# A change to a kernel

A Trainium2 kernel in raw Bass. Each change is traced through the code before it is run; then its result is given, and at the end why.

## The inputs

From the reference program:

~~~python
D_MODEL = 1024
BATCH = 1
SEQ = 256
DEPTH = 2
N_META = 16
GRID_W = 64
GLA_HEADS = 4
GLA_DK = 64
GLA_DV = 128
GLA_KEY = GLA_HEADS * GLA_DK
GLA_VAL = GLA_HEADS * GLA_DV
GLA_RANK = 16
GLA_TAU = 16.0
CHUNK = 64
ATT_HEADS = 8
ATT_KV_HEADS = 2
HEAD_DIM = 64
ATT_Q = ATT_HEADS * HEAD_DIM
ATT_KV = ATT_KV_HEADS * HEAD_DIM
Q_BLOCK = 128
ROPE_THETA = 10000.0
D_FF = 2816
EPS = 1e-6
IN_SIZES = (GLA_KEY, GLA_KEY, GLA_VAL, GLA_VAL, GLA_RANK, GLA_RANK,
            ATT_Q, ATT_KV, ATT_KV, D_MODEL, D_MODEL)
D_IN = sum(IN_SIZES)
SPLIT_POINTS = tuple(int(s) for s in np.cumsum(IN_SIZES)[:-1])
N_MIXERS = 2
N_CONV_LAYERS = (DEPTH + N_MIXERS - 1) // N_MIXERS
N_ATTN_LAYERS = DEPTH // N_MIXERS
CONV_WIDTH = 3
N_HEADS = 16
KV_LATENT = 128
N_IDX_HEADS = 8
IDX_DIM = 64
TOPK_MAX = 256
ATTN_IN_WIDTH = N_HEADS * KV_LATENT + KV_LATENT + N_IDX_HEADS * IDX_DIM + IDX_DIM + N_IDX_HEADS
N_BUCKETS = 32
MAX_DISTANCE = 128
N_GROUPS = 8
EXPERTS_PER_GROUP = 8
LN_EPS = 1e-5
def setup_inputs(seed=0):
    out = dict(first_inputs(seed))
    for name, value in second_inputs(seed + 1).items():
        if name != "x":
            out[name + "_2"] = value
    return out
def setup_inputs(seed=0):
    import zlib
    import numpy as np
    out = dict(_drawn_inputs(seed))
    spreads = {}
    factors = {'gla_gn': 3.408,
     'q_norm': 8.0,
     'k_norm': 8.0,
     'b_merge': 7.234,
     'kv_norm_g_2': 8.0,
     'kidx_ln_g_2': 6.977,
     'kidx_ln_b_2': 8.0,
     'router_bg_2': 8.0,
     'router_be_2': 8.0}
    for name, (base, spread) in spreads.items():
        noise = np.random.default_rng([zlib.crc32(name.encode()), seed]).standard_normal(out[name].shape)
        drawn = base * np.exp(spread * noise) if base else spread * noise
        out[name] = __import__('jax').numpy.asarray(drawn.astype(out[name].dtype))
    for name, factor in factors.items():
        out[name] = (out[name] * factor).astype(out[name].dtype)
    return out
~~~

## The kernel

This version passes the check below. Parts that the changes do not touch are left out, as marked.

~~~python
from contextlib import ExitStack
import numpy as np
import concourse.bass as bass
from concourse import mybir
ALU = mybir.AluOpType
ACT = mybir.ActivationFunctionType
AX = mybir.AxisListType
F32 = mybir.dt.float32
F32R = mybir.dt.float32r
I32 = mybir.dt.int32
P = 128
D = 1024
KD = D // P
SEQ, META = 256, 16
T = SEQ + META
TILES = [(0, 128), (128, 128), (256, 16)]
FF = 2816
NF = FF // P
# ... lines 19 to 29 left out
MORE = 16
NBLK = NE + MORE
GROUP = 4
NG0, NG = NE // GROUP, NBLK // GROUP
# ... lines 34 to 39 stand in the diff
    def __init__(self):
        self.at, self.n = {}, 0
    def add(self, name, n):
        self.at[name] = (self.n, n)
        self.n += n
    def __call__(self, buf, name, rows=P):
        a, n = self.at[name]
        return buf[0:rows, a:a + n]
def const_layout():
    c = Layout()
    for name, n in (("mean_d", 128), ("eps_rms", 1), ("eps_ln", 1), ("ident", 128), ("ones", 128), ("mean128", 128),
                    ("mean64", 128), ("swap", 128), ("before", 128), ("sum4", 32), ("low", 64), ("high", 64),
                    ("cos", T), ("sin", T), ("cosq", T), ("sinq", T), ("restart", T),
                    ("causal", 512), ("future", 512), ("onehot", 384), ("rev8", 8), ("steps8", 8), ("iota", 128),
                    ("row32", 1), ("one", 64), ("blocks", MORE), ("first", NE), ("late", NE), ("groups", 4)):
# ... lines 55 to 124 left out
        self.w13, self.w2, self.sel, self.g_full, self.xg, self.up, self.hs, self.t = w13, w2, sel, g_full, xg, up, hs, t
        self.sg, self.ht, self.y, self.ys, self.put, self.added, self.ps, self.ss = sg, ht, y, ys, put, added, ps, ss
class Steps:
    def __init__(self, eng, own):
        self.eng, self.own, self.sent, self.seen, self.last = eng, own, {}, {}, None
    def done(self, ins, sem=None):
        sem = sem or self.own
        self.sent[sem] = self.sent.get(sem, 0) + 1
        ins.then_inc(sem, 1)
        self.last = (sem, self.sent[sem])
    def settle(self):
        self.eng.wait_ge(*self.last)
    def need(self, sem, k=1):
        self.seen[sem] = self.seen.get(sem, 0) + k
        self.eng.wait_ge(sem, self.seen[sem])
def weight_plan(w):
    plan = []
    def rows(src, a=None, b=None):
        v = src.rearrange("(k p) n -> p k n", p=P)
        return v if a is None else v[:, :, a:b]
# ... lines 145 to 154 left out
    def ffn(l, j):
        for g in range(NF // 2):
            def up(buf, g=g):
# ... lines 158 to 175 left out
        def query(buf, wi=wi):
# ... lines 177 to 184 left out
        def by_pair(buf, src=w["w_pb"][l]):
# ... lines 186 to 202 left out
    for c in range(4):
        def view(buf, c=c):
            v = buf[:, :].rearrange("p (k n) -> p k n", k=NH2)
            return [(v, rows(w["attn_w_out_2"][0], 256 * c, 256 * c + 256))]
        plan.append((("d_out", c), view))
    plan.append((("moe", 1), None))
    return plan
def chunk_plan(plan):
    chunks = []
    def add(label, view, k, cols):
# ... lines 213 to 219 stand in the diff
                        "p (m k n) -> p m k n", m=2, k=KD)[:, m, :, ft * P:(ft + 1) * P], KD, P)
        elif kind == "down":
            for dt in range(2):
                add(label, lambda buf, dt=dt: buf[:, 0:11 * 256].rearrange(
                    "p (k n) -> p k n", k=11)[:, :, dt * P:(dt + 1) * P], 11, P)
        elif kind == "conv":
            for q in (1, 2, 0):
                add(label, lambda buf, q=q: buf[:, 0:KD * 384].rearrange(
                    "p (k n) -> p k n", k=KD)[:, :, q * P:(q + 1) * P], KD, P)
        elif kind == "pa":
            for x in (("pb", label[1]), label):
                for kk in range(4):
                    add(x, lambda buf, kk=kk: buf[:, 0:SLOT].rearrange(
                        "p (k n) -> p k n", k=4)[:, :, kk * 2 * P:(kk + 1) * 2 * P], 4, 2 * P)
        elif kind in ("out", "convout", "d_q"):
            for m in range(4):
                add(label, lambda buf, m=m: buf[:, 0:SLOT].rearrange(
                    "p (k n) -> p k n", k=KD)[:, :, m * P:(m + 1) * P], KD, P)
        elif kind == "d_out":
            for m in range(2):
                for h in range(2):
                    add(label, lambda buf, m=m, h=h: buf[:, 0:SLOT].rearrange(
                        "p (k n) -> p k n", k=NH2)[:, KD * h:KD * h + KD, m * P:(m + 1) * P], KD, P)
    return chunks
STEPS = 26
QUARTERS_FIRST = 8
# ... lines 246 to 251 stand in the diff
STATE_STEPS = (7, 8, 9, 10)
OUT_STEPS = (12, 14, 16, 18)
MEAN_STEP = 24
GATE_BANKS, WOVEN_BANK = (5, 6), 7
# ... lines 256 to 259 left out
def build_model(nc, w, cst_dram, small_dram, h0_dram, table_dram, out_dram):
    CL, SL = const_layout(), small_layout()
    with ExitStack() as ctx:
# ... lines 263 to 268 left out
        def rounded(view):
            return bass.AP(tensor=twins[view.tensor.name], offset=view.offset, ap=view.ap)
        def part(view):
            return rounded(view).bitcast(F32)
        def sem(name):
            return ctx.enter_context(nc.semaphore(name))
        CST, SM = sb("CST", [P, CL.n]), sb("SM", [P, SL.n])
        H = sb("H", [P, KD, T])
        XN = sb("XN", [P, KD, T], twin=True)
        SQ = sb("SQ", [P, KD, T], twin=True)
# ... lines 279 to 281 left out
        RING_B = [sb(f"wring{i}", [P, SLOT], twin=True) for i in range(RING)]
        RING_B.append(sb("wring3", [P, HIGHS * CHUNK], twin=True))
        ARENA = sb("ARENA", [P, ARENA_N], twin=True)
        bank = [ctx.enter_context(nc.psum_tensor(f"bank{i}", [P, 512], F32)) for i in range(8)]
        X2, R2 = H[:, :, 0:SEQ], XN[:, :, 0:SEQ]
        def const(name, rows=P):
            return CL(CST, name, rows)
        def small(name, rows=P):
            return SL(SM, name, rows)
        class Arena:
            def __init__(self, start=0):
                self.n = start
            def __call__(self, *shape):
                n = int(np.prod(shape))
                v = ARENA[:, self.n:self.n + n]
                self.n += n
                assert self.n <= ARENA_N, self.n
                names = "abcd"[:len(shape)]
                kw = {names[i]: shape[i] for i in range(1, len(shape))}
                return v.rearrange(f"p ({' '.join(names)}) -> p {' '.join(names)}", **kw) if kw else v
        bank_full = {e: [sem(f"bank{b}_full_{e}") for b in range(8)] for e in ("act", "dve")}
        bank_free = {e: [sem(f"bank{b}_free_{e}") for b in range(8)] for e in ("act", "dve")}
        act_step, dve_step = sem("act_step"), sem("dve_step")
# ... lines 305 to 310 stand in the diff
        h_loaded, norm_loaded, small_loaded = sem("h_loaded"), sem("norm_constants_loaded"), sem("smalls_loaded")
        first_gate = sem("first_gate_weights_loaded")
        cst_loaded = sem("constants_loaded")
# ... lines 314 to 319 left out
        xn_ready = sem("xn_ready")
        gate_scaled, silu_ready = sem("gate_scaled"), sem("silu_ready")
        hid_ready = sem("hid_ready")
        a2d, a2p = sem("act_result_for_dve"), sem("act_result_for_pe")
        d2a, d2p = sem("dve_result_for_act"), sem("dve_result_for_pe")
# ... lines 325 to 332 left out
        for l in range(2):
            M.append(MoeSignals(
                w13=[sem(f"moe{l}_w13_ready{i}") for i in range(GROUP)],
                w2=[sem(f"moe{l}_w2_ready{i}") for i in range(GROUP)],
                **{k: sem(f"moe{l}_{name}") for k, name in (
                    ("sel", "select_ready"), ("g_full", "gather_full"), ("xg", "gathered"), ("up", "up_full"),
# ... lines 339 to 343 left out
        where, count, owner, n = {}, [0] * RING, [None] * RING, 0
        for label, view in plan:
            if view is None:
                where[label] = (0, 0, owner + [before_it])
                n, owner = 0, [None] * RING
                continue
            s = n % RING
            n += 1
            count[s] += 16 * (len(view(RING_B[s])) - (label == ("up", 0, 0, 0)))
# ... lines 353 to 358 stand in the diff
            high = RING_B[RING][:, at:at + k * n].rearrange("p (k n) -> p k n", k=k)
            return view(RING_B[where[label][0]]), high
        chunk_use = {}
        last_use = {}
        squared = {}
        a = Arena()
        HID, SG = a(NF, T), a(2, T)
        HIDH = Arena(a.n)(NF, T)
        SSR = Arena(a.n + NF * T)(2, T)
# ... lines 368 to 387 stand in the diff
        CK, CKN, CKT, KX, KN2, WI = a(SEQ), a(SEQ), a(2, P), a(SEQ), a(SEQ), a(2, 8)
        QI, Q2, O2 = a(4, SEQ), a(NH2, SEQ), a(NH2, SEQ)
        MSK = a(2, SEQ)
        SC, WK = Arena(a.n)(2, SEQ), Arena(a.n + 2 * SEQ)(2, SEQ)
# ... lines 392 to 394 left out
        a = Arena()
# ... lines 396 to 413 left out
        def _(pe):
            st = Steps(pe, None)
            held = {}
            def claim(b):
                if b in held:
                    st.need(bank_free[held.pop(b)][b])
            def products(b, reader, freer, groups):
                claim(b)
                for g in groups:
                    if g is None:
                        st.done(ins, rows_done)
                        st.settle()
                        continue
                    for i, (o, l, r) in enumerate(g):
                        ins = nc.tensor.matmul(o, l, r, start=(i == 0), stop=(i == len(g) - 1))
                st.done(ins, bank_full[reader][b])
                if freer:
                    held[b] = freer
            def turns(b, reader, freer, items):
                claim(b)
                for o, i in items:
                    n = i.shape[0]
                    ins = nc.tensor.transpose(o, i, const("ident", n)[:, 0:n])
                st.done(ins, bank_full[reader][b])
                if freer:
                    held[b] = freer
            def slot(label):
                s, ready, _ = where[label]
                pe.wait_ge(w_ready[s], ready)
                return RING_B[s]
            def used(label):
                last_use[label] = st.last
            progress = {"chunk": 0}
            def split_sum(o, tiles, start=True, stop=True, before=None, cols=slice(0, P), again=False):
                if not again:
# ... lines 449 to 455 stand in the diff
                    for j, (a_, x) in enumerate(((low, xh), (high, xl), (high, xh))):
                        ins = nc.tensor.matmul(o, rounded(a_[:, k, cols]), rounded(x),
                                               start=(start and k == 0 and j == 0),
                                               stop=(stop and k == len(tiles) - 1 and j == 2))
                return ins
            def chunk_done(ins, s):
# ... lines 462 to 472 stand in the diff
                return [x[:, k, 0:n] for k in range(KD)]
            def pairs(high, low, n, m=T):
                return [(high[:, k, 0:m], low[:, k, 0:m]) for k in range(n)]
            def column_means(b, wgt, tiles, reader, first=0):
                if first == 0:
                    claim(b)
                for k, x in enumerate(tiles, first):
                    st.need(sq_ready)
                    ins = nc.tensor.matmul(bank[b][:, 0:x.shape[1]], const(wgt), x, start=(k == 0), stop=(k == KD - 1))
                if k == KD - 1:
                    st.done(ins, bank_full[reader][b])
            def rms_norm(squares=SQ, n=T):
                column_means(7, "mean_d", rows(squares, n), "act")
            def layer_norm(b, order=range(KD)):
                claim(b)
# ... lines 488 to 494 left out
            def ffn(l, j):
                n = SEQ if (l, j) == (1, 1) else T
                tiles = pairs(SQ, XN, KD, n)
# ... lines 498 to 511 left out
                tiles = pairs(HIDH, HID, NF, n)
                for c in range(4):
                    for h in range(2):
                        for dt in range(2):
                            b = (4 if c % 2 == 0 else 0) + dt
                            if h == 0:
                                claim(b)
                            ins = split_sum(bank[b][:, 0:n], tiles[h * 11:h * 11 + 11], start=(h == 0), stop=(h == 1),
                                            before=(lambda f: st.need(hid_ready)) if (c, dt) == (0, 0) else None)
                            if h == 1:
                                chunk_done(ins, bank_full["dve"][b])
                                held[b] = "dve"
                            else:
                                chunk_done(ins, half_used)
                        if c > 0 and h == 0 and (l, j) != (0, 1):
# ... lines 527 to 590 stand in the diff
                units = [(h, t) for h in range(8) for t in range(3)]
                def scores(n):
                    h, t = units[n]
                    a_, nt = TILES[t]
                    hp = 64 * (h % 2)
                    products(n % 2, "dve", "dve",
                             [[(bank[n % 2][0:nt, 0:T], QR[hp:hp + 64, h // 2, a_:a_ + nt],
                                QR[hp:hp + 64, 4, :])]])
                def turn_rows(n):
                    h, t = units[n]
                    nt = TILES[t][1]
                    st.need(d2p)
                    turns(2 + n % 2, "dve", None,
                          [(bank[2 + n % 2][0:nk, kt * P:kt * P + nt], PR[0:nt, n % 3, c:c + nk])
                           for kt, (c, nk) in enumerate(TILES)])
                def values(n):
                    h, t = units[n]
                    a_, nt = TILES[t]
# ... lines 609 to 622 left out
                def keys_turned(t):
                    c, nt = TILES[t]
# ... lines 625 to 638 left out
                def meta_scores():
                    def one(d, h):
# ... lines 641 to 731 left out
                tiles = pairs(GAH, GA, KD)
# ... lines 733 to 759 left out
            def attention():
# ... lines 761 to 838 left out
                tiles = pairs(O2H, O2, NH2, SEQ)
# ... lines 840 to 846 left out
            def experts(l):
# ... lines 848 to 917 left out
                def group(i):
                    peeled = isinstance(i, int)
                    gather(i)
                    for u in range(GROUP):
# ... lines 922 to 929 left out
                        ins.then_inc(m.up, 1)
# ... lines 931 to 966 left out
        def _(act):
            st = Steps(act, act_step)
            A = nc.scalar.activation
            def mark(s):
                st.settle()
                st.done(act.nop(), s)
            def copy(out, b, view, s=None):
                st.need(bank_full["act"][b])
                st.done(A(out, view, ACT.Copy), s or bank_free["act"][b])
            progress = {"chunk": 0}
            def high_part():
                c = progress["chunk"]
                progress["chunk"] += 1
                s, ready, _ = where[chunks[c][0]]
                if c == 0:
                    act.wait_ge(first_gate, 16)
                else:
                    act.wait_ge(w_ready[s], ready)
                if c >= HIGHS:
                    act.wait_ge(*chunk_use[c - HIGHS])
                w_, high = chunk_views(c)
                st.done(A(rounded(high), w_, ACT.Copy), wh_ready)
# ... lines 989 to 1002 left out
            def deviation(out, b, eps, n, s):
                st.need(bank_full["act"][b])
                st.done(A(out, bank[b][:, 0:n], ACT.Sqrt, bias=const(eps)), s)
# ... lines 1006 to 1070 left out
            def gate_tile(l, g):
                b, at = GATE_BANKS[g % 2], l * 16 + g
                st.need(bank_full["act"][b])
                st.done(A((GA, GB)[g // 8][:, g % 8, :], bank[b][:, 0:T], ACT.Tanh, scale=0.5,
                          bias=small("bmerge")[:, at:at + 1]), bank_free["act"][b])
            def mixer(l):
                rms_norm()
# ... lines 1078 to 1108 stand in the diff
                A(QD[:, 1], GT[:, 2:4, :], ACT.Exp)
                A(KI[:, 1], GT[:, 2:4, :], ACT.Exp, scale=-1.0)
                A(KE[:, 0], EL[:, 0:2, :], ACT.Exp)
                A(KE[:, 1], KE[:, 1], ACT.Exp)
                st.done(A(DEC, BC[:, :, 63:256:64], ACT.Exp), a2d)
                if l == 0:
# ... lines 1115 to 1120 stand in the diff
                        h, t = units[n]
                        nt = TILES[t][1]
                        st.need(d2a)
                        st.done(A(PR[0:nt, n % 3, :], bank[n % 2][0:nt, 0:T], ACT.Exp,
                                  bias=ST1[0:nt, n % 8, 0:1], accum_out=ST1[0:nt, n % 8, 1:2]), a2d)
                    if 2 <= n < STEPS and units[n - 2][1] == 2 and units[n - 2][0] % 2 == 1:
                        hp = units[n - 2][0] // 2
                        b = 4
                        st.need(bank_full["act"][b])
                        st.done(A(BT[:, hp, :], bank[b][:, 0:T], ACT.Copy))
                        st.done(A(rounded(BTH[:, hp, :]), bank[b][:, 0:T], ACT.Copy), bank_free["act"][b])
                        mark(o_made)
# ... lines 1133 to 1144 stand in the diff
                mark(bank_free["act"][0])
                for i in range(15):
                    if 4 <= i < 8:
                        for k in (2 * i - 8, 2 * i - 7):
                            st.need(y_sum)
                            st.done(A(rounded(GAH[:, k, :]), bank[2 + k % 4][:, 0:T], ACT.Copy), y_high)
                    high_part()
# ... lines 1152 to 1170 left out
            def attention():
# ... lines 1172 to 1195 left out
                for n in range(len(units) + 3):
                    if n < len(units):
# ... lines 1198 to 1200 left out
                        st.done(A(PR2[:, n % 3, 0:ns], LG2[:, n % 2, 0:ns], ACT.Exp,
                                  scale=-1.0, bias=ST2[:, n % 8, 1:2], accum_out=ST2[:, n % 8, 2:3]), a2d)
# ... lines 1203 to 1215 left out
            def experts(l):
# ... lines 1217 to 1224 left out
                def rows_out(b):
                    act.wait_ge(m.y, b + 1)
                    atleast(act, m.added, b)
                    A(YS[:, :], DOWN[:, :], ACT.Copy).then_inc(m.ys, 1)
                def group(i):
                    peeled = isinstance(i, int)
                    for u in range(GROUP):
                        b = GROUP * i + u
                        act.wait_ge(m.up, b + 1)
                        atleast(act, m.t, b)
                        A(HS[:, :], UP[:, :], ACT.Copy).then_inc(m.hs, 1)
# ... lines 1236 to 1261 left out
        def _(dve):
# ... lines 1263 to 1265 left out
            def mark(s):
                st.settle()
                st.done(dve.nop(), s)
            def then(ins, s=None):
                st.done(ins, s)
                st.settle()
# ... lines 1272 to 1286 left out
            def normed(gain, at, out, s, n=T):
                st.need(std_ready)
                then(v.reciprocal(RS[:, 0:n], RS[:, 0:n]))
                for k in range(KD):
                    st.done(STT(out[:, k, 0:n], H[:, k, 0:n], small(gain)[:, at + k:at + k + 1], RS[:, 0:n],
                                ALU.mult, ALU.mult), s)
            def layer_norm(b, gain, bias, i):
                st.need(bank_full["dve"][b])
                for k in range(KD):
                    st.done(TT(R2[:, k, :], R2[:, k, :], bank[b][:, 0:SEQ], ALU.subtract), d2a)
                mark(bank_free["dve"][b])
                st.need(std_ready)
                then(v.reciprocal(RS[:, 0:SEQ], RS[:, 0:SEQ]))
                for k in range(KD + 1):
                    if k < KD:
                        st.done(TT(R2[:, k, :], R2[:, k, :], RS[:, 0:SEQ], ALU.mult))
                        scaled = st.last
                    if k > 0:
                        at = i * KD + k - 1
                        dve.wait_ge(*before)
                        st.done(TS(X2[:, k - 1, :], R2[:, k - 1, :], small(gain)[:, at:at + 1],
                                   small(bias)[:, at:at + 1], ALU.mult, ALU.add), x_tile)
                    before = scaled
            def sum_from(b, k):
# ... lines 1311 to 1316 stand in the diff
                            part(SQ[:, k, :]), ALU.mult, ALU.subtract), xn_ready)
            def ffn(l, j):
                if (l, j) == (0, 0):
# ... lines 1320 to 1324 left out
                for f in range(NF):
# ... lines 1326 to 1332 left out
                    then(TT(rounded(HIDH[:, f, 0:n]), SSR[:, f % 2, 0:n], bank[pair + 1][:, 0:n], ALU.mult),
                         bank_free["dve"][pair + 1])
                    st.done(TT(rounded(HID[:, f, 0:n]), HID[:, f, 0:n], part(HIDH[:, f, 0:n]), ALU.subtract), hid_ready)
                for c in range(4):
                    for dt in range(2):
                        b, k = (4 if c % 2 == 0 else 0) + dt, 2 * c + dt
                        st.need(bank_full["dve"][b])
                        st.done(STT(H[:, k, 0:n], bank[b][:, 0:n], 0.5, H[:, k, 0:n], ALU.mult, ALU.add), h_tile)
                        mark(bank_free["dve"][b])
# ... lines 1342 to 1397 stand in the diff
                    if n < len(units):
                        nt, s = TILES[units[n][1]][1], n % 8
                        st.need(bank_full["dve"][n % 2])
                        st.done(v.tensor_reduce(ST1[0:nt, s, 0:1], bank[n % 2][0:nt, 0:T], AX.X, ALU.max,
                                                negate=True), d2a)
                    if 1 <= n <= len(units):
                        m = n - 1
                        nt, s = TILES[units[m][1]][1], m % 8
                        st.need(a2d)
                        then(v.reciprocal(ST1[0:nt, s, 2:3], ST1[0:nt, s, 1:2]), bank_free["dve"][m % 2])
                        st.done(TS(PR[0:nt, m % 3, :], PR[0:nt, m % 3, :], ST1[0:nt, s, 2:3], None, ALU.mult), d2p)
                    if n >= 2:
                        m = n - 2
                        nt, b = TILES[units[m][1]][1], 2 + m % 2
# ... lines 1412 to 1415 left out
                    if n - 1 in KEY_STEPS:
                        t = KEY_STEPS.index(n - 1)
                        nt = TILES[t][1]
# ... lines 1419 to 1435 left out
                    if n - 1 in STATE_STEPS:
# ... lines 1437 to 1439 left out
                        for q in range(2):
# ... lines 1441 to 1446 left out
                            for tile in range(2):
                                cs = slice(tile * P, tile * P + P)
                                st.done(STT(ST[:, d, s, cs], ST[:, d, s - 1, cs], DEC[:, 2 * d + tile, c:c + 1],
                                            src[:, cs], ALU.mult, ALU.add),
                                        bank_free["dve"][WOVEN_BANK] if q == 1 and tile == 1 else None)
                            st.settle()
                    if n - 1 in OUT_STEPS:
# ... lines 1454 to 1459 stand in the diff
                    for i in range(2):
                        b, k = 2 + 2 * (kk % 2) + i, 2 * kk + i
                        st.need(bank_full["dve"][b])
                        st.done(STT(GB[:, k, :], GB[:, k, :], 1.0, bank[b][:, 0:T], ALU.add, ALU.mult),
                                bank_free["dve"][b])
                def head_scaled(h):
# ... lines 1466 to 1468 left out
                    st.done(STT(rounded(ATH[:, h, :]), AT[:, h, :], g, bank[b][:, 0:T], ALU.mult, ALU.mult))
                    then(STT(AT[:, h, :], AT[:, h, :], g, bank[b][:, 0:T], ALU.mult, ALU.mult), bank_free["dve"][b])
                    st.done(TT(rounded(AT[:, h, :]), AT[:, h, :], part(ATH[:, h, :]), ALU.subtract), heads_ready)
# ... lines 1472 to 1587 left out
            def experts(l):
# ... lines 1589 to 1619 left out
                then(v.tensor_tensor_scan(CNT[:, 1, :], const("one"), CNT[:, 0, :], 0.0, ALU.mult, ALU.add))
# ... lines 1621 to 1660 left out
                def select(i, done_before):
                    atleast(dve, m.ss, done_before)
                    atleast(dve, m.g_full, 2 * i)
                    for t in range(2):
                        TS(GS[:, t, :], const("iota"), SLC[:, t:t + 1], None, ALU.is_equal).then_inc(m.ss, 1)
# ... lines 1666 to 1726 left out
        def _(pool):
            st = Steps(pool, None)
            def low_parts(first, n):
                for c in range(first, first + n):
                    low, high = chunk_views(c)
                    pool.wait_ge(wh_ready, c + 1)
                    st.done(nc.gpsimd.tensor_tensor(rounded(low), low, part(high), ALU.subtract), wl_ready)
            n_q, n_out = (len([c for c in chunks if c[0][0] == kind]) for kind in ("d_q", "d_out"))
            at = len(chunks) - n_q - n_out
            def low_outputs(o, high, n, first=0):
                for h in range(first, n):
                    st.need(o_made)
                    st.done(nc.gpsimd.tensor_tensor(rounded(o[:, h, :]), o[:, h, :], part(high[:, h, :]),
                                                    ALU.subtract), xl_ready)
            done = 0
# ... lines 1742 to 1753 stand in the diff
            for h in range(0, NH2, 4):
                for t, dst in ((0, BIAS0), (1, BIAS1)):
                    n = P * (t + 1)
# ... lines 1757 to 1759 left out
            st.done(nc.gpsimd.tensor_tensor(rounded(R2), X2, part(SQ[:, :, 0:SEQ]), ALU.subtract), xl_ready)
            low_parts(at, n_q + HIGHS)
            low_outputs(O2, O2H, NH2)
            low_parts(at + n_q + HIGHS, n_out - HIGHS)
        @block.sync
        def _(sp):
# ... lines 1766 to 1776 left out
            def expert_weights(l, i, own):
                for u in range(GROUP):
                    b = GROUP * i + u
                    e = b if own else sp.value_load(IDS[0:1, bass.ds(b - NE, 1)], min_val=0, max_val=NE - 1)
                    sp.wait_ge(M[l].up, b - GROUP + 1)
# ... lines 1782 to 1785 left out
            for label, view in plan:
                s, _, before = where[label]
                if view is None:
# ... lines 1789 to 1796 left out
                    for u in range(GROUP):
                        sp.wait_ge(*last_use[first[u]])
                        load_w13(l, u, u)
                    if l == 0:
                        sp.wait_ge(*last_use["down", 1, 1, 3, 1])
# ... lines 1802 to 1812 left out
                if before is not None:
                    sp.wait_ge(*last_use[before])
# ... lines 1815 to 1826 left out
def pack_smalls(x):
# ... lines 1828 to 1832 left out
    def tiles(v):
# ... lines 1834 to 1836 left out
    put("gains", tiles(x["norm_gains"]))
# ... lines 1838 to 1852 left out
    a, _ = s.at["gla_w"]
# ... lines 1854 to 1873 left out
~~~

## The check

Each version is built for the chip and then run in the instruction-level simulator with its race detector on. The run must end, and the outputs must be finite and agree with the reference within bounds. A version can fail by a data race, a semaphore race, a deadlock, NaN or inf, wrong values, a read of memory that it has not written, or a refusal by the build. The simulator fills memory that was never written with NaN and refuses most reads of bytes that still belong to an earlier tile.

## Change 1, to the kernel above

~~~diff
--- before.py
+++ after.py
@@ -34,6 +34,10 @@
 RING = 3
 SLOT = 4096
 HIGHS, CHUNK = 3, 1408
+ROUNDED_BY_VECTOR = ("in4", "in0", "in1", "in2", "gate")
+QUERY_BANKS, KEY_BANK, GLA_BANKS = (2, 0, 4, 5), 1, (3, 6, 7, 3)
+VALUE_BANKS, TURN_BANKS, R_BANKS = (6, 7, 3, 6), (7, 3, 6), (7, 3, 6, 7)
+NORM_ORDER = ((4, KEY_BANK),) + tuple(enumerate(QUERY_BANKS))
 PUT_ORDER = (0, 4, 1, 5, 2, 6, 3, 7)
 SUM_ORDER = (0, 1, 4, 5, 2, 3, 6, 7)
 class Layout:
@@ -213,7 +217,11 @@
         chunks.append((label, k, cols, view))
     for label, _ in plan:
         kind = label[0]
-        if kind == "up":
+        if kind in ROUNDED_BY_VECTOR:
+            for m in range(4):
+                add(label, lambda buf, m=m: buf[:, :].rearrange(
+                    "p (k n) -> p k n", k=KD)[:, :, m * P:(m + 1) * P], KD, P)
+        elif kind == "up":
             for ft in range(2):
                 for m in range(2):
                     add(label, lambda buf, m=m, ft=ft: buf[:, 0:SLOT].rearrange(
@@ -246,6 +254,7 @@
 QUARTERS = [2 + (n % 4 == 3) if n < 24 else 1 for n in range(STEPS)]
 GATES_DONE = [range((QUARTERS_FIRST + sum(QUARTERS[:n])) // 4, (QUARTERS_FIRST + sum(QUARTERS[:n + 1])) // 4)
               for n in range(STEPS)]
+GATE_HIGHS = [1] + [n + 1 for n in range(STEPS) for g in GATES_DONE[n] if 2 <= g <= 12]
 KEY_STEPS = (1, 2, 3)
 SCORE_STEPS = (4, 5)
 META_STEP = 6
@@ -305,6 +314,7 @@
         w_ready = [sem(f"w_ready{i}") for i in range(RING)]
         half_used = sem("half_sum_done")
         wh_ready, wl_ready = sem("weights_high_ready"), sem("weights_low_ready")
+        wv_ready, zn_ready = sem("weights_low_ready_by_vector"), sem("mixer_input_ready")
         x_made, xh_ready, xl_ready = sem("split_input_ready"), sem("input_high_ready"), sem("input_low_ready")
         xa_ready, o_made = sem("attention_input_high_ready"), sem("head_output_ready")
         x_at = {}
@@ -353,6 +363,11 @@
             where[label] = (s, count[s], owner[s])
             owner[s] = before_it = label
         chunks = chunk_plan(plan)
+        by_vector = [c[0][0] in ROUNDED_BY_VECTOR for c in chunks]
+        low_at = []
+        for c in range(len(chunks)):
+            n_vector = sum(by_vector[:c + 1])
+            low_at.append((wv_ready, n_vector) if by_vector[c] else (wl_ready, c + 1 - n_vector))
         def chunk_views(c):
             label, k, n, view = chunks[c]
             at = c % HIGHS * CHUNK
@@ -368,20 +383,21 @@
         BROW = RW.rearrange("p k n -> p (k n)")[:, 0:ROW]
         WARM = ARENA[:, ARENA_N - 2:ARENA_N]
         a = Arena()
-        QK, VA, RA, LR, VB = a(4, T), a(3, 512), a(4, T), a(T), a(3, 128)
+        KET = Arena(0)(3, 2, 256)
+        QK, LR, _ = a(4, T), a(T), a(176)
+        VA, RA, VB = a(3, 512), a(4, T), a(3, 128)
         QR, GA, GB, BT, AT = a(5, T), a(KD, T), a(KD, T), a(4, T), a(4, T)
         PR, PT, ST1 = a(3, T), a(2, 3, 128), a(8, 4)
         GT, BC, EL = a(4, T), a(4, T), a(4, T)
-        QB, XR = Arena(a.n)(5, T), Arena(a.n + 5 * T)(5, T)
+        QB, XR = GB[:, 0:5, :], GA[:, 3:8, :]
         QD, KI = a(2, 2, T), a(2, 2, T)
         HSQ = Arena(a.n)(KD, T)
         KE = a(2, 2, T)
         BTH, ATH, GAH = GT, BC, GB
-        KET = SQ[:, 0:6, :].rearrange("p a b -> p (a b)")[:, 0:1536].rearrange("p (a b c) -> p a b c", a=3, b=2)
+        S2, VT = Arena(a.n)(5, T), Arena(a.n + 5 * T)(4, T)
         ST = a(2, 4, 256)
         ATT, ATT2, ATM, DEC = a(8, 64), a(8, 64), a(2, 64), a(4, 4)
-        OSQ, OSTD = EL, SQ[:, 6, :]
-        S2 = SQ[:, 0:5, :]
+        OSQ, OSTD = EL, a(T)
         a = Arena()
         CV_C, CV_U, CV_T, CV_V, CV_H = a(2, SEQ), a(2, SEQ + 2), a(2, SEQ), a(KD, SEQ), a(KD, SEQ)
         a = Arena()
@@ -449,7 +465,7 @@
                     progress["chunk"] += 1
                 c = progress["chunk"] - 1
                 low, high = chunk_views(c)
-                pe.wait_ge(wl_ready, c + 1)
+                pe.wait_ge(*low_at[c])
                 for k, (xh, xl) in enumerate(tiles):
                     if before:
                         before(k)
@@ -462,11 +478,11 @@
                 st.done(ins, s)
                 chunk_use[progress["chunk"] - 1] = st.last
                 last_use[chunks[progress["chunk"] - 1][0]] = st.last
-            def split_products(b, reader, tiles):
+            def split_products(b, reader, tiles, freer=None, before=None):
                 claim(b)
                 n = tiles[0][0].shape[1]
-                chunk_done(split_sum(bank[b][:, 0:n], tiles), bank_full[reader][b])
-                held[b] = reader
+                chunk_done(split_sum(bank[b][:, 0:n], tiles, before=before), bank_full[reader][b])
+                held[b] = freer or reader
             def cols_of(label, n):
                 return slot(label)[:, 0:KD * n].rearrange("p (k n) -> p k n", k=KD)
             def rows(x, n=T):
@@ -527,64 +543,61 @@
                             column_means(7, "mean_d", rows(SQ, n)[2 * c - 2:2 * c], "act", 2 * c - 2)
                 if (l, j) != (0, 1):
                     column_means(7, "mean_d", rows(SQ, n)[KD - 2:], "act", KD - 2)
-            def gate_quarters(l):
+            def gate_quarters():
                 for g in range(16):
-                    v, b, m = cols_of(("gate", l, g // 4), 512), GATE_BANKS[g % 2], g % 4
+                    b = GATE_BANKS[g % 2]
                     claim(b)
+                    c = progress["chunk"]
+                    progress["chunk"] += 1
+                    low, high = chunk_views(c)
+                    pe.wait_ge(*low_at[c])
                     for k in range(KD):
-                        ins = nc.tensor.matmul(bank[b][:, 0:T], v[:, k, m * P:(m + 1) * P], XN[:, k, :], start=(k == 0),
-                                               stop=(k == KD - 1))
+                        for j, (a_, x) in enumerate(((low, SQ), (high, XN), (high, SQ))):
+                            ins = nc.tensor.matmul(bank[b][:, 0:T], rounded(a_[:, k, :]), rounded(x[:, k, :]),
+                                                   start=(k == 0 and j == 0), stop=(k == KD - 1 and j == 2))
                         if k in (1, 3, 5):
                             yield
-                    st.done(ins, bank_full["act"][b])
+                    chunk_done(ins, bank_full["act"][b])
                     held[b] = "act"
-                    if m == 3:
-                        used(("gate", l, g // 4))
                     yield
             def mixer(l):
-                st.need(xn_ready, KD)
-                gates = gate_quarters(l)
+                st.need(zn_ready, KD)
+                gates = gate_quarters()
                 v = cols_of(("in3", l), 304)
+                products(KEY_BANK, "act", "dve",
+                         [[(bank[KEY_BANK][:, 0:T], v[:, k, 48:176], x) for k, x in enumerate(rows(XN))]])
                 products(0, "dve", "dve",
                          [[(bank[0][0:48, 0:T], v[:, k, 0:48], x) for k, x in enumerate(rows(XN))]])
-                products(1, "act", "dve", [[(bank[1][:, 0:T], v[:, k, 48:176], x) for k, x in enumerate(rows(XN))]])
                 products(3, "act", "act",
                          [[(bank[3][0:nt, t * P:(t + 1) * P], XN[:, k, a:a + nt], v[:, k, 176:304])
                            for k in range(KD)] for t, (a, nt) in enumerate(TILES)])
                 used(("in3", l))
-                v = cols_of(("in4", l), 512)
-                for m in range(4):
-                    products(4 + m, "act", "dve",
-                             [[(bank[4 + m][:, 0:T], v[:, k, m * P:(m + 1) * P], x) for k, x in enumerate(rows(XN))]])
-                used(("in4", l))
-                v = cols_of(("in0", l), 512)
-                for m in range(4):
-                    products(m, "act", "act",
-                             [[(bank[m][:, 0:T], v[:, k, m * P:(m + 1) * P], x) for k, x in enumerate(rows(XN))]])
-                used(("in0", l))
+                claim(0)
                 for i in range(4):
                     d, tile = i // 2, i % 2
                     products(4 + i, "dve", "dve",
                              [[(bank[4 + i][:, 0:T],
                                 small("gla_w")[32 * d:32 * d + 16, l * 256 + tile * P:l * 256 + tile * P + P],
                                 LR[32 * d:32 * d + 16, :])]])
-                for i in range(5):
-                    products(i, "act", None, [[(bank[i][:, 0:T], const("mean64"), S2[:, i, :])]])
-                v = cols_of(("in1", l), 512)
-                for t, (a_, nt) in enumerate(TILES):
-                    b = (6, 7, 6)[t]
-                    products(b, "act", "act",
-                             [[(bank[b][0:nt, :], XN[:, k, a_:a_ + nt], v[:, k, :]) for k in range(KD)]])
-                used(("in1", l))
-                for i in range(5):
+                tiles = pairs(SQ, XN, KD)
+                for m, b in enumerate(QUERY_BANKS):
+                    split_products(b, "act", tiles, "dve", (lambda k: st.need(xn_ready)) if m == 0 else None)
+                for m, b in enumerate(GLA_BANKS):
+                    split_products(b, "act", tiles)
+                    if m == 0:
+                        for i, mb in NORM_ORDER:
+                            products(mb, "act", None, [[(bank[mb][:, 0:T], const("mean64"), S2[:, i, :])]])
+                for b in VALUE_BANKS:
+                    split_products(b, "act", tiles)
+                for i, b in NORM_ORDER:
                     st.need(d2p)
-                    products(i, "dve", "dve", [[(bank[i][:, 0:T], const("swap"), XR[:, i, :])]])
-                v = cols_of(("in2", l), 512)
-                for m in range(4):
-                    b = (6, 7)[m % 2]
-                    products(b, "act", "act",
-                             [[(bank[b][:, 0:T], v[:, k, m * P:(m + 1) * P], x) for k, x in enumerate(rows(XN))]])
-                used(("in2", l))
+                    products(b, "dve", "dve", [[(bank[b][:, 0:T], const("swap"), XR[:, i, :])]])
+                st.need(a2p)
+                for b, (a_, nt) in zip(TURN_BANKS, TILES):
+                    turns(b, "act", "act",
+                          [(bank[b][0:nt, m * P:(m + 1) * P], VT[:, m, a_:a_ + nt]) for m in range(4)])
+                for b in R_BANKS:
+                    split_products(b, "act", tiles)
                 for _ in range(QUARTERS_FIRST):
                     next(gates)
                 st.need(d2p)
@@ -1078,31 +1091,47 @@
                 if l == 0:
                     act.wait_ge(cst_loaded, 16)
                     act.wait_ge(small_loaded, 16)
-                st.need(bank_full["act"][1])
-                st.done(A(S2[:, 4, :], bank[1][:, 0:T], ACT.Square), a2d)
+                for k in range(KD):
+                    st.need(zn_ready)
+                    st.done(A(rounded(SQ[:, k, :]), XN[:, k, :], ACT.Copy), xh_ready)
+                st.need(bank_full["act"][KEY_BANK])
+                st.done(A(S2[:, 4, :], bank[KEY_BANK][:, 0:T], ACT.Square), a2d)
+                for _ in range(HIGHS):
+                    high_part()
                 st.need(bank_full["act"][3])
                 st.done(A(VB[:, 0:2, :], bank[3][:, 0:256].rearrange("p (a b) -> p a b", a=2), ACT.Copy))
                 st.done(A(VB[0:META, 2, :], bank[3][0:META, 256:384], ACT.Copy), bank_free["act"][3])
-                for i in range(4):
-                    st.need(bank_full["act"][4 + i])
-                    st.done(A(S2[:, i, :], bank[4 + i][:, 0:T], ACT.Square), a2d)
-                for m in range(4):
-                    copy(QK[:, m, :], m, bank[m][:, 0:T])
-                for i in range(5):
-                    deviation(S2[:, i, :], i, "eps_rms", T, a2d)
-                for t, (a_, nt) in enumerate(TILES):
-                    b = (6, 7, 6)[t]
+                for i, b in enumerate(QUERY_BANKS):
+                    st.need(bank_full["act"][b])
+                    st.done(A(S2[:, i, :], bank[b][:, 0:T], ACT.Square), a2d)
+                    high_part()
+                for m, b in enumerate(GLA_BANKS):
+                    copy(QK[:, m, :], b, bank[b][:, 0:T])
+                    high_part()
+                    if m == 0:
+                        for i, mb in NORM_ORDER:
+                            deviation(S2[:, i, :], mb, "eps_rms", T, a2d)
+                    elif m == 1:
+                        st.need(d2a)
+                        st.done(A(EL, GT, ACT.Abs))
+                        absolute = st.last
+                    elif m == 2:
+                        act.wait_ge(*absolute)
+                        st.done(A(EL, EL, ACT.Exp, scale=-1.0))
+                        exponential = st.last
+                    else:
+                        act.wait_ge(*exponential)
+                        st.done(A(EL, EL, ACT.Ln, bias=const("one")[:, 0:1]), a2d)
+                for m, b in enumerate(VALUE_BANKS):
+                    copy(VT[:, m, :], b, bank[b][:, 0:T])
+                    high_part()
+                mark(a2p)
+                for t, (b, (a_, nt)) in enumerate(zip(TURN_BANKS, TILES)):
                     copy(VA[0:nt, t, :], b, bank[b][0:nt, :])
-                st.need(d2a)
-                st.done(A(EL, GT, ACT.Abs))
-                st.settle()
-                st.done(A(EL, EL, ACT.Exp, scale=-1.0))
-                st.settle()
-                st.done(A(EL, EL, ACT.Ln, bias=const("one")[:, 0:1]), a2d)
-                for m in range(4):
-                    b = (6, 7)[m % 2]
+                for m, b in enumerate(R_BANKS):
                     st.need(bank_full["act"][b])
                     st.done(A(RA[:, m, :], bank[b][:, 0:T], ACT.Silu), bank_free["act"][b])
+                    high_part()
                 st.need(d2a)
                 A(QD[:, 0], BC[:, 0:2, :], ACT.Exp)
                 A(KI[:, 0], BC[:, 0:2, :], ACT.Exp, scale=-1.0)
@@ -1115,6 +1144,8 @@
                     store_bias_rows()
                 for g in range(QUARTERS_FIRST // 4):
                     gate_tile(l, g)
+                    if g == 0:
+                        high_part()
                 units = [(h, t) for h in range(8) for t in range(3)]
                 for n in range(STEPS + 1):
                     if n < len(units):
@@ -1133,12 +1164,14 @@
                     if n > 0:
                         for g in GATES_DONE[n - 1]:
                             gate_tile(l, g)
+                    for _ in range(GATE_HIGHS.count(n)):
+                        high_part()
                     if n - 1 in OUT_STEPS:
                         h = OUT_STEPS.index(n - 1)
                         st.need(bank_full["act"][WOVEN_BANK])
                         st.done(A(OSQ[:, h, :], bank[WOVEN_BANK][:, 0:T], ACT.Square), sq_ready)
                         squared[l, h] = st.last
-                    if n in (22, 23, 24):
+                    if n in (22, 24, 26):
                         high_part()
                 st.need(bank_full["act"][0])
                 st.done(A(OSTD, bank[0][:, 0:T], ACT.Sqrt, bias=const("eps_rms")), a2d)
@@ -1311,6 +1344,12 @@
                 st.need(bank_full["dve"][b])
                 st.done(STT(R2[:, k, :], X2[:, k, :], ALPHA, bank[b][:, 0:SEQ], ALU.mult, ALU.add), sum_tile)
                 mark(bank_free["dve"][b])
+            vector_chunks = iter([c for c in range(len(chunks)) if by_vector[c]])
+            def low_part():
+                c = next(vector_chunks)
+                low, high = chunk_views(c)
+                dve.wait_ge(wh_ready, c + 1)
+                st.done(TT(rounded(low), low, part(high), ALU.subtract), wv_ready)
             def gained_low(k, at):
                 st.need(xh_ready)
                 st.done(STT(rounded(XN[:, k, :]), H[:, k, :], small("gains")[:, at + k:at + k + 1],
@@ -1342,56 +1381,76 @@
                         if (l, j) == (0, 1):
                             gained_low(k, 3 * KD)
             def mixer(l):
-                normed("gains", (l * 3 + 1) * KD, XN, xn_ready)
+                normed("gains", (l * 3 + 1) * KD, XN, zn_ready)
                 if l == 0:
                     dve.wait_ge(cst_loaded, 16)
                     dve.wait_ge(small_loaded, 16)
                 if l == 0:
                     then(TS(small("bmerge"), small("bmerge"), 0.5, None, ALU.mult))
+                def query_out(i, b):
+                    st.need(a2d)
+                    st.done(v.tensor_copy(QB[:, i, :], bank[b][:, 0:T]), bank_free["dve"][b])
+                query_out(4, KEY_BANK)
                 st.need(bank_full["dve"][0])
                 st.done(v.tensor_copy(LR[0:16, :], bank[0][0:16, 0:T]))
                 st.done(v.tensor_copy(LR[32:48, :], bank[0][32:48, 0:T]), bank_free["dve"][0])
-                for i, b in ((4, 1), (0, 4), (1, 5), (2, 6), (3, 7)):
-                    st.need(a2d)
-                    st.done(v.tensor_copy(QB[:, i, :], bank[b][:, 0:T]), bank_free["dve"][b])
+                for _ in range(HIGHS):
+                    low_part()
+                dve.wait_ge(*last_use[("in3", l)])
+                for k in range(KD):
+                    st.need(xh_ready)
+                    st.done(TT(rounded(XN[:, k, :]), XN[:, k, :], part(SQ[:, k, :]), ALU.subtract), xn_ready)
                 for i in range(4):
                     st.need(bank_full["dve"][4 + i])
                     st.done(TS(GT[:, i, :], bank[4 + i][:, 0:T], small("gla_b")[:, l * 4 + i:l * 4 + i + 1], None,
                                ALU.add), bank_free["dve"][4 + i])
                 st.settle()
                 st.done(TS(BC, GT, 0.0, None, ALU.min), d2a)
-                for i in range(5):
+                for i, b in enumerate(QUERY_BANKS):
+                    query_out(i, b)
+                    low_part()
+                low_part()
+                for n, (i, b) in enumerate(NORM_ORDER):
                     st.need(a2d)
                     then(v.reciprocal(S2[:, i, :], S2[:, i, :]))
                     g = small("qn" if i < 4 else "kn")[:, l:l + 1]
                     st.done(STT(XR[:, i, :], QB[:, i, :], g, S2[:, i, :], ALU.mult, ALU.mult), d2p)
-                st.settle()
-                for i in range(5):
-                    cos, sin = (const("cosq"), const("sinq")) if i < 4 else (const("cos"), const("sin"))
-                    st.done(TT(QR[:, i, :], XR[:, i, :], cos, ALU.mult))
-                    st.need(bank_full["dve"][i])
-                    then(TT(QB[:, i, :], bank[i][:, 0:T], sin, ALU.mult), bank_free["dve"][i])
-                    st.done(TT(QR[:, i, :], QR[:, i, :], QB[:, i, :], ALU.add), None if i < 4 else d2p)
+                    if n in (1, 3, 4):
+                        low_part()
+                low_part()
                 st.need(a2d)
                 then(TT(GT, BC, EL, ALU.subtract))
                 then(TS(GT, GT, 1.0 / 16.0, None, ALU.mult))
                 for i in range(4):
                     st.done(v.tensor_tensor_scan(BC[:, i, :], const("restart"), GT[:, i, :], 0.0, ALU.mult, ALU.add))
                 st.settle()
-                def chunks(x):
+                low_part()
+                def chunks_of(x):
                     return x[:, 0:SEQ].rearrange("p (c n) -> p c n", c=4)
                 for i in range(4):
                     total = BC[:, i, 63:256:64].unsqueeze(2).to_broadcast([P, 4, 64])
-                    st.done(TT(chunks(EL[:, i, :]), total, chunks(BC[:, i, :]), ALU.subtract))
+                    st.done(TT(chunks_of(EL[:, i, :]), total, chunks_of(BC[:, i, :]), ALU.subtract))
                     st.done(TT(EL[:, i, SEQ:T], BC[:, i, T - 1:T].to_broadcast([P, META]), BC[:, i, SEQ:T],
                                ALU.subtract))
                 then(TT(KE[:, 1], BC[:, 2:4, :], GT[:, 2:4, :], ALU.subtract))
                 st.done(TT(GT[:, 2:4, :], EL[:, 2:4, :], GT[:, 2:4, :], ALU.add), d2a)
+                for n, (i, b) in enumerate(NORM_ORDER):
+                    cos, sin = (const("cosq"), const("sinq")) if i < 4 else (const("cos"), const("sin"))
+                    st.done(TT(QR[:, i, :], XR[:, i, :], cos, ALU.mult))
+                    st.need(bank_full["dve"][b])
+                    then(TT(QB[:, i, :], bank[b][:, 0:T], sin, ALU.mult), bank_free["dve"][b])
+                    st.done(TT(QR[:, i, :], QR[:, i, :], QB[:, i, :], ALU.add), None if n < 4 else d2p)
+                    if n in (0, 2):
+                        low_part()
+                low_part()
                 st.need(a2d)
                 for d in range(2):
                     st.done(STT(QD[:, d], QD[:, d], 0.125, QK[:, 0:2, :], ALU.mult, ALU.mult))
                     st.done(TT(KI[:, d], KI[:, d], QK[:, 2:4, :], ALU.mult))
                     st.done(TT(KE[:, d], KE[:, d], QK[:, 2:4, :], ALU.mult), gla_ready if d else None)
+                    low_part()
+                low_part()
+                low_part()
                 units = [(h, t) for h in range(8) for t in range(3)]
                 WB = bank[WOVEN_BANK]
                 for n in range(len(units) + 2):
@@ -1454,6 +1513,8 @@
                         h = OUT_STEPS.index(n - 1)
                         dve.wait_ge(*squared[l, h])
                         st.done(TT(AT[:, h, :], WB[:, 0:T], RA[:, h, :], ALU.mult), bank_free["dve"][WOVEN_BANK])
+                    for _ in range(GATE_HIGHS.count(n - 1)):
+                        low_part()
                 st.need(a2d)
                 st.done(v.reciprocal(OSTD, OSTD), d2p)
                 def gated(kk):
@@ -1742,12 +1803,13 @@
             for l in range(2):
                 n_ffn = len([c for c in chunks if c[0][0] in ("up", "down") and c[0][1:3] == (l, 0)])
                 low_parts(done, n_ffn)
+                done += n_ffn + len([c for c in chunks if c[0][0] in ROUNDED_BY_VECTOR and c[0][1] == l])
                 low_outputs(BT, BTH, 3)
-                low_parts(done + n_ffn, HIGHS)
+                low_parts(done, 2)
                 low_outputs(BT, BTH, 4, 3)
                 n_mixer = len([c for c in chunks if c[0][0] in ("pa", "pb", "out") and c[0][1] == l])
-                low_parts(done + n_ffn + HIGHS, n_mixer + n_ffn - HIGHS)
-                done += 2 * n_ffn + n_mixer
+                low_parts(done + 2, n_mixer + n_ffn - 2)
+                done += n_mixer + n_ffn
             low_parts(done, at - done)
             pool.wait_ge(tbl_w, 16 * COPIES)
             pool.wait_ge(x_tile, x_at["attention"])
~~~

### Trace

1. The hunks in diff order:
   - Bank and order tuples: QUERY (2,0,4,5), KEY 1, GLA (3,6,7,3), VALUE (6,7,3,6), TURN (7,3,6), R (7,3,6,7).
   - in4, in0, in1, in2 and gate become chunks of 8x128 = 1024 columns, four per label, 32 a layer.
   - `GATE_HIGHS`, semaphores `wv_ready` and `zn_ready`, and table `low_at`.
   - Arena: KET over columns 0..1536; QB in GB, XR in GA[3:8]; S2 and VT over the coming ST; OSTD at the end.
   - PE, ACT and DVE mixers re-ordered; `d_q`-style splits with SQ as the high part and XN as the low.
   - Pool skips the 32 chunks and rounds 2, not 3, before the last head pair.

2. Space. QK 1088 + LR 272 + pad 176 = 1536, exactly KET's 3*2*256. The running total is 4544 after VB, 14048 after ST1, 17312 after EL, 19488 after KI, 20576 after KE. ST 2048 + ATT 512 + ATT2 512 + ATM 128 + DEC 16 + OSTD 272 ends at 24064; the old end was 23616. `ARENA_N` is left out, so the assert and WARM's distance from OSTD cannot be settled.

3. Aliases. Is QK still read when KET is written? The last reader is `KE[:, d]` with d = 1, which raises `gla_ready`. KET comes from turned KE, so it is later; the exact copy lines are left out. LR's reader is the gate-decay product, far earlier. S2 is 20576..21936 and VT 21936..23024; DEC starts at 23776, clear of both. ST and ATT, which do cover them, are written in the step loop, after score results whose PE products follow the VT transposes.

4. XR in GA[3:8] against `gate_tile`. Before the loop only GA[0] and GA[1] are written. GA[3] comes from g = 3, at ACT n = 4, after `d2a` waits on DVE reductions that follow every read of XR. GB starts at g = 8, later still. QB and XR therefore survive as long as they are needed.

5. XN and SQ. `normed(..., zn_ready)` gives 8; PE needs 8 and ACT needs 1 eight times. ACT writes SQ[k] after the norm's means were consumed. DVE rewrites XN[k] only after `st.need(xh_ready)` and `dve.wait_ge(*last_use[("in3", l)])`; the in3 products on banks 1, 0, 3 end with bank 3, whose semaphore that is. TensorE matmuls complete in program order, as the Trainium skill's TensorE page says, so all three reads are over. PE's `before` takes 8 of `xn_ready` with m == 0, matching 8 increments. SQ must live until gate 15; S2, KET and OSTD have left it.

6. Bank claims on PE. Bank 1 is held for DVE and freed by `query_out(4, KEY_BANK)`. Bank 0 is claimed bare, which orders LR before its reader. Banks 4..7 are held for DVE and freed by the GT adds. QUERY banks go ACT Square, `a2d`, DVE copy, free, so the two readers of one bank are ordered. Means use freer None: is the swap into the same bank safe? `st.need(d2p)` follows XR, which follows the `a2d` of `deviation`, the only reader. GLA, VALUE, TURN and R rotate 3, 6, 7 under ACT frees; gates take 5 (DVE free from the swap) and 6 (ACT free). Each claim has a matching release.

7. Counts of chunks V0..V31. ACT before the loop: 3 + 4 + 4 + 4 + 4 + 1 = 20; `GATE_HIGHS` has 1 + 11 = 12; total 32. DVE: 3 + 4 + 1 + 3 + 1 + 1 + 2 + 1 + 2 + 2 = 20, plus 12. `low_at` counts vector chunks inclusively for `wv_ready`, and c + 1 minus that count for `wl_ready`.

8. Deadlock before the loop? ACT's V3..V6 wait on uses of V0..V3, whose lows DVE makes before the matching `query_out`. V7 follows QK0 (V4, already rounded). DVE's V8, V9, V10 inside the norm loop follow ACT copies of V5, V6, V7; ACT passes its five deviations first and `need(d2a)` is met by BC. V11 follows VT0 (V8). V12..V14 follow VT1..VT3, needing lows 9..11, all made. The first rotation waits for a swap, which PE issues after V11. V15 follows R0 (V12), and V12's low precedes the rotations. The last `a2d` needs lows V13..V15, made just before. V18 is written after R3; V19 after gate 0, whose low V16 is made in the d loop. No cycle among the printed waits; `store_bias_rows` is left out.

9. Inside the loop. Quarters after 8 first: 10, 12, 14, 17, 19, 21 ... 64. V20's high is at ACT n = 1 (its slot's gate 1 is over), its low at DVE n = 2, and gate 4 starts in step 3. Middle: V23 waits for gate 4, done at n = 5; high at 6, low at 7, gate 7 starts in step 9. Last: V31 waits for gate 12, done at n = 19; high at 20, low at 21, gate 15 starts in step 23. The pb highs at 22, 24, 26 wait for gates 13 (n = 21), 14 (n = 23), 15 (n = 25). Each is met in time.

10. Pool. `low_outputs(BT, BTH, 3)`, then two chunks (highs at 22 and 24), then the fourth pair made at ACT n = 25, then the third chunk at 26. The order matches ACT's. `done` advances by n_ffn + 32, then n_mixer + n_ffn.

11. Signal order. `a2d`: S2[4], S2[0..3], five deviations, Ln, DEC; DVE consumes 5, 5, 1, 1 in `NORM_ORDER`. `d2p`: five XR, then one at n == 4, consumed by five swaps and one wait. `a2p` is marked after VT3 and consumed by the turns.

12. Same-engine hazards on DVE. Does XR read QB unsettled? The `then(v.reciprocal(...))` before it waits for a later instruction on a FIFO engine. QR's read of XR lost its own settle, but the `then` calls on GT and the scan settle lie between. KE is settled before GT's sum. EL's Abs, Exp, Ln are chained by `absolute` and `exponential`, so nothing reads stale bytes.

13. Values. Transposes take VT [128, nt] to bank[0:nt, 128m], giving VA's old layout with 512 columns. The gate sums low*high, high*low, high*high, as `split_sum` does, and in3 reads XN before it is reduced. Operands under `rounded` (SQ, XN, ring buffers) all have twins.

14. Weighing: no printed line shows a fault. The riskiest new access is DVE overwriting XN with its low part; the wait on `last_use[("in3", l)]` with `xh_ready` closes it. The unseen `ARENA_N` and the hidden KET and ST lines remain as residual risk. The forecast is a pass.

Verdict before the run: it passes the check (chance of passing: 77 in 100).

### Result

The version passed the check. It also gave the right result on a Trainium2 chip.

## Why change 1 passed

A near version failed with a data race:

~~~text
RaceCondition: Single-core race (core 0)
READ(ARENA) without proper synchronization with prior op WRITE(ARENA) which is DVE instruction #139, but this READ is only synchronized with DVE instructions through #136.
Prior Instruction I-16635 : DVE TensorCopy wait:S[bank0_full_dve]>=14 out=[dt.float32@ARENA_set+1088:[[24128, 16], [1, 272]]] in=[dt.float32@bank0_set:[[512, 16], [1, 272]]]  update:S[dve_step]++1
[cut]
~~~

From that version to this one:

~~~diff
--- before.py
+++ after.py
@@ -573,4 +573,5 @@
                            for k in range(KD)] for t, (a, nt) in enumerate(TILES)])
                 used(("in3", l))
+                claim(0)
                 for i in range(4):
                     d, tile = i // 2, i % 2
~~~

Bank 0 is where it could most easily break. The decay products read `LR[32 * d:32 * d + 16, :]` on TensorE, and VectorE writes LR from bank 0. Only the second copy raises `bank_free["dve"][0]`; the first raises VectorE's own step.

Before the change, TensorE ran the four in0 products on banks 0 to 3 ahead of the decay products. Their claim of bank 0 waited for that free, and so for LR. The change moves them behind the decay products, onto banks 3, 6 and 7, and the next product on bank 0 (second in `QUERY_BANKS`) comes after the decay products, whose claims cover banks 4 to 7. The bare `claim(0)` restores the wait. It pops the entry in `held`, so the later claim of bank 0 waits for nothing twice.

The near version differs by that line alone. Its message names a TensorCopy waiting on `bank0_full_dve`, writing 16 partitions at ARENA column 1088: QK's 4 × 272 columns end there, so this is `LR[0:16, :]`. The reader is not named; likely it is the first decay product, synchronized only through #136, short of #139.

The rule comes from code and message: a cross-engine read needs a wait covering the write. That the second copy's signal covers the first rests on VectorE's in-order queue, strict FIFO in the Trainium skill's PSUM page, and on the detector's acceptance.

The trace in hindsight. Step 6 decided it: "Bank 0 is claimed bare, which orders LR before its reader." That is the line whose absence raced, although step 14 ranked the XN overwrite as riskier. The recounts agree: the arena ends at 24064, 20 vector chunks precede the loop, 12 follow, and the quarters reach 64.

Step 2 left `ARENA_N` open. The near version's message prints a partition step of 24128, so the layout fits and `WARM` at 24126 lies past OSTD. Steps 2, 3 and 8 rested on left-out lines (`ARENA_N`, the KET copies, `store_bias_rows`); the pass settles these for the simulator, and the stated chip run gave the right result.

To carry over. When products are moved or dropped on an engine, list the bank claims that went with them, and check whether such a claim was also the only wait ordering another engine's SBUF write before a later read.
